# A change to a kernel

A Trainium2 kernel in raw Bass. Each change is traced through the code before it is run; then its result is given, and at the end why.

## The inputs

From the reference program:

~~~python
D_MODEL = 1024
BATCH = 1
SEQ = 256
DEPTH = 2
DIFF_HEADS = 4
DIFF_HEAD_DIM = 64
DIFF_V_DIM = 2 * DIFF_HEAD_DIM
DIFF_WIDTH = DIFF_HEADS * DIFF_V_DIM
WIN_HEADS = 8
WIN_KV_HEADS = 2
WIN_GROUP = WIN_HEADS // WIN_KV_HEADS
WIN_HEAD_DIM = 64
WIN_WIDTH = WIN_HEADS * WIN_HEAD_DIM
WINDOW = 128
BLOCK = 128
REL_BUCKETS = 32
REL_MAX_DIST = 128
TOTAL_HEADS = DIFF_HEADS + WIN_HEADS
C_DQ = DIFF_HEADS * 2 * DIFF_HEAD_DIM
C_DK = DIFF_HEADS * 2 * DIFF_HEAD_DIM
C_DV = DIFF_WIDTH
C_WQ = WIN_WIDTH
C_WK = WIN_KV_HEADS * WIN_HEAD_DIM
C_WV = WIN_KV_HEADS * WIN_HEAD_DIM
C_GATE = 2 * D_MODEL
IN_COLS = C_DQ + C_DK + C_DV + C_WQ + C_WK + C_WV + C_GATE
IN_SPLITS = (C_DQ, C_DQ + C_DK, C_DQ + C_DK + C_DV, C_DQ + C_DK + C_DV + C_WQ,
             C_DQ + C_DK + C_DV + C_WQ + C_WK, C_DQ + C_DK + C_DV + C_WQ + C_WK + C_WV)
N_GROUPS = 4
EXPERTS_PER_GROUP = 8
N_EXPERTS = N_GROUPS * EXPERTS_PER_GROUP
TOP_K = 2
EXPERT_HIDDEN = 512
MOE_BLOCK = 128
RMS_EPS = 1e-6
def setup_inputs(seed: int = 0) -> dict:
    key = jax.random.key(seed)
    ks = jax.random.split(key, 20)
    def nrm(k, shape, s):
        return jax.random.normal(k, shape, jnp.float32) * s
    L, D, F, E = DEPTH, D_MODEL, EXPERT_HIDDEN, N_EXPERTS
    return {
        'x': nrm(ks[0], (BATCH, SEQ, D), 1.0),
        'w_in': nrm(ks[1], (L, D, IN_COLS), D ** -0.5),
        'diff_lambda': nrm(ks[2], (L, 4, DIFF_HEAD_DIM), 0.1),
        'diff_subln': 1.0 + nrm(ks[3], (L, DIFF_V_DIM), 0.02),
        'win_sink': nrm(ks[4], (L, WIN_HEADS), 0.5),
        'w_branch_diff': nrm(ks[5], (L, DIFF_WIDTH, D), DIFF_WIDTH ** -0.5),
        'w_branch_win': nrm(ks[6], (L, WIN_WIDTH, D), WIN_WIDTH ** -0.5),
        'w_out': nrm(ks[7], (L, D, D), D ** -0.5),
        'rel_bias': nrm(ks[8], (REL_BUCKETS, TOTAL_HEADS), 0.5),
        'norm_mix': 1.0 + nrm(ks[9], (L, D), 0.02),
        'norm_ffn': 1.0 + nrm(ks[10], (L, D), 0.02),
        'w_router_group': nrm(ks[11], (L, D, N_GROUPS), D ** -0.5),
        'b_router_group': nrm(ks[12], (L, N_GROUPS), 0.01),
        'w_router_expert': nrm(ks[13], (L, D, E), D ** -0.5),
        'b_router_expert': nrm(ks[14], (L, E), 0.01),
        'w_exp_gate': nrm(ks[15], (L, E, D, F), D ** -0.5),
        'w_exp_up': nrm(ks[16], (L, E, D, F), D ** -0.5),
        'w_exp_down': nrm(ks[17], (L, E, F, D), F ** -0.5),
        'norm_final': 1.0 + nrm(ks[18], (D,), 0.02),
    }
def setup_inputs(seed=0):
    import zlib
    import numpy as np
    out = dict(_drawn_inputs(seed))
    spreads = {}
    factors = {'win_sink': 8.0, 'b_router_group': 2.926, 'norm_final': 8.506, 'b_router_expert': 3.342}
    for name, (base, spread) in spreads.items():
        noise = np.random.default_rng([zlib.crc32(name.encode()), seed]).standard_normal(out[name].shape)
        drawn = base * np.exp(spread * noise) if base else spread * noise
        out[name] = __import__('jax').numpy.asarray(drawn.astype(out[name].dtype))
    for name, factor in factors.items():
        out[name] = (out[name] * factor).astype(out[name].dtype)
    return out
~~~

## The kernel

This version passes the check below. Parts that the changes do not touch are left out, as marked.

~~~python
import math
from contextlib import ExitStack
import concourse.bass as bass
import numpy as np
from concourse import mybir
F32 = mybir.dt.float32
I32 = mybir.dt.int32
U32 = mybir.dt.uint32
ALU = mybir.AluOpType
ACT = mybir.ActivationFunctionType
AX = mybir.AxisListType
P = 128
DEPTH, S, D = 2, 256, 1024
TT = S // P
KD = D // P
DH, WH, KVH, HD = 4, 8, 2, 64
DW = DH * 2 * HD
WINDOW, BUCKETS = 128, 32
HEADS = DH + WH
GROUPS, PER_GROUP = 4, 8
E = GROUPS * PER_GROUP
F = 512
KF = F // P
SCALE = HD ** -0.5
EPS = 1e-6
NEG = -1e30
C_DQ, C_DK, C_DV, C_WQ = 0, DW, 2 * DW, 3 * DW
C_WKV = 4 * DW
C_GATE = C_WKV + 2 * KVH * HD
IN_COLS = C_GATE + 2 * D
REL = 2 * S - 1
SPAN = 3 * P
RING = 6
UNITS_MIX = 12
QUAD = 4
QUADS = E // QUAD
TURNS_MIX = UNITS_MIX // RING
TURNS_QUAD = 3 * QUAD // RING
TURNS_FIRST = 1
LATE_TURNS = 2
TURNS_LAYER = TURNS_MIX + TURNS_FIRST + TURNS_QUAD * (QUADS - 1)
UNIT = KD * 512
SLOTS = 32
ROUNDS = S // SLOTS
ITEMS = DH + WH // 2
GATE_TILES = 2 * KD
RG = 8
RW = RG + E
X_LOADED = 3
QKV_OUT = 17
EARLY = 15
QKV_ACT = (QKV_OUT + 1) // 2
QKV_DVE = QKV_OUT // 2
ADDS_MIX = 2 * TT
ADDS_LAYER = ADDS_MIX + QUADS * 2 * TT
DVE_STEPS_MIX = 53
T_ID, T_TRI, T_ONES, T_IOTA = 0, P, 2 * P, 3 * P
T_GROUP = T_IOTA + S
T_LI = T_GROUP + E
T_OMLI = T_LI + DEPTH
T_W = T_OMLI + DEPTH
def lambda_init(layer):
    return 0.8 - 0.6 * math.exp(-0.3 * layer)
def shape_tables():
    t = np.zeros((P, T_W), np.float32)
    i = np.arange(P)
    t[i, T_ID + i] = 1.0
    t[:, T_TRI:T_TRI + P] = i[:, None] < i[None, :]
    t[:, T_ONES:T_ONES + P] = 1.0
    t[:, T_IOTA:T_IOTA + S] = 1 + np.arange(S)
    t[:, T_GROUP:T_GROUP + E] = 1 + np.arange(E) // PER_GROUP
    for layer in range(DEPTH):
        t[:, T_LI + layer] = lambda_init(layer)
        t[:, T_OMLI + layer] = 1.0 - lambda_init(layer)
    hot = np.zeros((BUCKETS + 1, REL), np.float32)
    half, exact = BUCKETS // 2, BUCKETS // 4
# ... lines 77 to 90 left out
def build(nc, A, out):
    ds = bass.ds
    with ExitStack() as ctx:
        def sb(name, shape, dt=F32):
            return ctx.enter_context(nc.sbuf_tensor(name, shape, dt))
        def pb(name, shape):
            return ctx.enter_context(nc.psum_tensor(name, shape, F32))
        def sem(name):
            return ctx.enter_context(nc.semaphore(name))
        ring = sb("ring", [P, RING, 8, 512])
        late = sb("late", [P, 2 * UNIT + HEADS * SPAN])
        tab = sb("tab", [P, T_W])
        gain_mix = sb("gain_mix", [P, D])
        gain_ffn = sb("gain_ffn", [P, D])
        sub_g = sb("sub_g", [P, DEPTH])
        sinks = sb("sinks", [P, DEPTH, WH])
        lam2 = sb("lam2", [P, DEPTH, 2])
        neg_lam = sb("neg_lam", [P, DEPTH])
        w_r = sb("w_r", [P, DEPTH, KD, RW])
        b_r = sb("b_r", [P, DEPTH, RW])
        relx = sb("relx", [BUCKETS + 1, HEADS])
        eps_c = sb("eps_c", [P, 1])
        warm = sb("warm", [P, 1])
        x = sb("x", [P, TT, D])
        h = sb("h", [P, TT, D])
        hT = sb("hT", [P, KD, S])
        ss = sb("ss", [P, TT])
        rs = sb("rs", [P, TT])
        kdup = sb("kdup", [P, KVH, S])
        wv = sb("wv", [P, TT, KVH * HD])
# ... lines 121 to 124 left out
        sinkexp = sb("sinkexp", [P, 2, 4])
        rec = sb("rec", [P, 2, 4])
        lg = sb("lg", [P, TT, RW])
        masked = sb("masked", [P, TT, E])
# ... lines 129 to 140 left out
        def view(name, tensor, start, shape, rows=P):
            pattern = "p " + " ".join("abcd"[:len(tensor.shape) - 1]) + " -> p (" + " ".join("abcd"[:len(tensor.shape) - 1]) + ")"
            flat = tensor[...].rearrange(pattern) if len(tensor.shape) > 2 else tensor[...]
            flat = flat[0:rows, start:start + math.prod(shape)]
            if len(shape) == 1:
                return flat
            names = "abcd"[:len(shape)]
            return flat.rearrange("p (" + " ".join(names) + ") -> p " + " ".join(names),
                                  **dict(zip(names, shape)))
# ... lines 150 to 163 left out
        junk = (view("junk_mix", hT, 0, (D,)), view("junk_ffn", gates, g2, (D,)))
        lamp = view("lamp", late, UNIT // 2 + DH * S, (DEPTH, 4, HD))
        xg = view("xg", gates, 0, (KD, P))
        ys = view("ys", gates, D, (D,))
# ... lines 168 to 177 left out
        o_wsel = view("o_wsel", gates, g2 + 1728, (TT, SLOTS))
        ident = tab[:, T_ID:T_ID + P]
        tri = tab[:, T_TRI:T_TRI + P]
        ones = tab[:, T_ONES:T_ONES + P]
        iota = tab[:, T_IOTA:T_IOTA + S]
        hot = gates[:, 0, :, :].rearrange("p a b -> p (a b)")[0:BUCKETS + 1, 0:REL]
        f_sb = gates[:, 0, :, :].rearrange("p a b -> p (a b)")[0:HEADS, 1024:1024 + REL]
# ... lines 185 to 188 left out
        scratch = nc.dram_tensor("bias_scratch", (HEADS, 2 * S), F32)
        bias_src_in = sem("bias_src_in")
        tab_in = sem("tab_in")
        const_in = sem("const_in")
        x_in = [sem(f"x_in{t}") for t in range(TT)]
        slot_in = [sem(f"slot_in{i}") for i in range(RING)]
        late_in = [sem(f"late_in_{n}") for n in ("gate", "up", "down")]
        gu_free = sem("gu_free")
        down_free = sem("down_free")
        norm_step = sem("norm_step")
        wkv_in = sem("wkv_in")
        gain_mix_in = sem("gain_mix_in")
        gain_ffn_in = sem("gain_ffn_in")
        gain_free = sem("gain_free")
        bias_row = sem("bias_row")
        bias_row_sb = sem("bias_row_sb")
        bias_out = sem("bias_out")
        bias_in = sem("bias_in")
        lam_sums = sem("lam_sums")
        lam_exp = sem("lam_exp")
        pre_step = sem("pre_step")
        eps_ready = sem("eps_ready")
        x_added = sem("x_added")
        squared = sem("squared")
        root_ready = sem("root_ready")
        h_ready = sem("h_ready")
        hT_psum = sem("hT_psum")
        hT_act = sem("hT_act")
        hT_dve = sem("hT_dve")
        proj_done = sem("proj_done")
        proj_act = sem("proj_act")
        proj_dve = sem("proj_dve")
        gates_ready = sem("gates_ready")
# ... lines 222 to 273 left out
        def fl(a, pair):
            return a[:, 2 * pair:2 * pair + 2, :].rearrange("p a b -> p (a b)")
        def kn(s):
            return ring[:, s, :, :]
        def kw(s):
            return ring[:, s, :, :].rearrange("p k n -> p (k n)").rearrange("p (k n) -> p k n", k=KF)
        BIAS_SRC, CONSTS = 3, 4
        block = ctx.enter_context(nc.Block())
        @block.sync
        def _(sp):
            for t in range(TT):
                sp.dma_start(x[:, t, :], A["x"].rearrange("b (t p) d -> p (b t) d", p=P)[:, t, :]).then_inc(x_in[t], 16)
            MIX_PROJ = QKV_OUT + GATE_TILES
            proj_last = [4, 8, 13, QKV_OUT] + [QKV_OUT + 4 * (i + 1) for i in range(4)]
            with sp.Fori(0, DEPTH) as l:
                def expert(index, where, i):
                    name = ("w_exp_gate", "w_exp_up", "w_exp_down")[i]
                    s = 3 * where + i
                    if where == 2:
                        dst, arrives = (late_down if i == 2 else late_gu[:, i, :, :]), late_in[i]
                    else:
                        dst, arrives = (kw(s) if i == 2 else kn(s)), slot_in[s]
                    order = "o (k p) n -> p (o k) n" if i == 2 else "o (p k) n -> p (o k) n"
                    return sp.dma_start(dst, A[name].rearrange("l e a b -> (l e) a b")[
                        ds(index, 1), :, :].rearrange(order, p=P)).then_inc(arrives, 16)
                sp.wait_ge(gain_free, l * 2 + 1)
                sp.dma_start(gain_mix[:, :], A["norm_mix"][ds(l, 1), :].broadcast_to((P, D))).then_inc(gain_mix_in, 16)
                sp.wait_ge(tab_in, 16)
                sp.wait_ge(bias_src_in, 16 * BIAS_SRC)
                cols = [C_DQ, C_DK, C_DV, C_WQ] + [C_GATE + 512 * i for i in range(4)]
                for u, c in enumerate(cols):
                    if u < RING:
                        sp.wait_ge(down_free if u % 3 == 2 else gu_free, l * E + (u // 3 + 1))
                        sp.sem_inc(sp_marks, 1)
                    else:
                        sp.wait_ge(proj_done, l * MIX_PROJ + proj_last[u - RING])
                    sp.dma_start(kn(u % RING), A["w_in"][ds(l, 1), :, c:c + 512].rearrange(
                        "o (k p) n -> p (o k) n", p=P)).then_inc(slot_in[u % RING], 16)
                    if u == 1:
                        sp.dma_start(wkv[:, :, :], A["w_in"][ds(l, 1), :, C_WKV:C_GATE].rearrange(
                            "o (k p) n -> p (o k) n", p=P)).then_inc(wkv_in, 16)
                    if u == 3:
                        sp.dma_start(gain_ffn[:, :], A["norm_ffn"][ds(l, 1), :].broadcast_to((P, D))).then_inc(gain_ffn_in, 16)
                for u, name in ((8, "w_branch_diff"), (9, "w_branch_win")):
                    sp.wait_ge(proj_done, l * MIX_PROJ + proj_last[u - RING])
                    sp.dma_start(kw(u % RING), A[name][ds(l, 1), :, :].rearrange(
                        "o (k p) n -> p (o k) n", p=P)).then_inc(slot_in[u % RING], 16)
                for u, c in ((10, 0), (11, 512)):
                    sp.wait_ge(proj_done, l * MIX_PROJ + proj_last[u - RING])
                    sp.dma_start(kn(u % RING), A["w_out"][ds(l, 1), :, c:c + 512].rearrange(
                        "o (k p) n -> p (o k) n", p=P)).then_inc(slot_in[u % RING], 16)
                sp.wait_ge(proj_done, l * MIX_PROJ + proj_last[6])
# ... lines 326 to 349 left out
                with sp.Fori(0, E // 2 - 3) as pair:
                    for odd in range(2):
# ... lines 352 to 358 left out
                        expert(index, odd, 2)
            sp.wait_ge(gain_free, DEPTH * 2 + 1)
            sp.dma_start(gain_mix[:, :], A["norm_final"].unsqueeze(0).broadcast_to((P, D))).then_inc(gain_mix_in, 16)
            out_v = out.rearrange("b (t p) d -> p (b t) d", p=P)
            for t in range(TT):
                sp.wait_ge(h_ready, DEPTH * (2 * TT) + t + 1)
                sp.dma_start(out_v[:, t, :], h[:, t, :]).then_inc(y_out, 16)
            sp.wait_ge(y_out, TT * 16)
        @block.gpsimd
        def _(pool):
            pool.memset(eps_c[:, :], EPS).then_inc(eps_ready, 1)
            pool.memset(w_r[:, :, :, GROUPS:RG], 0.0).then_inc(router_pad, 1)
            pool.memset(b_r[:, :, GROUPS:RG], NEG).then_inc(router_pad, 1)
            pool.dma_start(lamp[:, :, :, :],
                           A["diff_lambda"].unsqueeze(0).broadcast_to((P, DEPTH, 4, HD))).then_inc(const_in, 16)
            pool.dma_start(sub_g[:, :], A["diff_subln"].rearrange("l p -> p l"), allow_slow_non_contiguous=True).then_inc(const_in, 16)
            pool.dma_start(sinks[:, :, :], A["win_sink"].unsqueeze(0).broadcast_to((P, DEPTH, WH))).then_inc(const_in, 16)
            pool.dma_start(b_r[:, :, RG:RW],
                           A["b_router_expert"].unsqueeze(0).broadcast_to((P, DEPTH, E))).then_inc(const_in, 16)
            pool.wait_ge(bias_row_sb, 1)
            pool.dma_start(scratch.ap()[:, 0:REL], f_sb).then_inc(bias_out, 16)
            pool.wait_ge(bias_out, 16)
            spread = bass.AP(scratch, 0, [[1, P], [2 * S, HEADS], [1, SPAN]])
            pool.dma_start(bias_t[:, :, :], spread).then_inc(bias_in, 16)
            for l in range(DEPTH):
                pool.dma_start(w_r[:, l, :, 0:GROUPS],
                               A["w_router_group"][l].rearrange("(p k) n -> p k n", p=P)).then_inc(router_in, 16)
                pool.dma_start(w_r[:, l, :, RG:RW],
                               A["w_router_expert"][l].rearrange("(p k) n -> p k n", p=P)).then_inc(router_in, 16)
            pool.dma_start(b_r[:, :, 0:GROUPS],
                           A["b_router_group"].unsqueeze(0).broadcast_to((P, DEPTH, GROUPS))).then_inc(router_in, 16)
            for l in range(1, DEPTH):
                pool.wait_ge(proj_done, l * (QKV_OUT + GATE_TILES) + 1)
                pool.dma_start(bias_t[:, :, :], spread).then_inc(bias_in, 16)
        @block.tensor
        def _(pe):
            pe.wait_ge(bias_src_in, 16 * BIAS_SRC)
            pe.matmul(psA[0:HEADS, 0, 0:REL], relx[:, :], hot, start=True, stop=True).then_inc(bias_row, 1)
            pe.wait_ge(tab_in, 16)
            def transposes(l, norm, t):
                pe.wait_ge(h_ready, l * (2 * TT) + (norm * TT + t + 1))
                dst = psT if t == 0 else psO
                for b in range(2):
                    for k in range(4):
                        i = pe.transpose(dst[:, b, k * P:(k + 1) * P], h[:, t, (4 * b + k) * P:(4 * b + k + 1) * P], ident)
                    i.then_inc(hT_psum, 1)
            def hT_copied(l, norm, t):
                pe.wait_ge(hT_act, l * (2 * TT) + (norm * TT + t + 1))
                pe.wait_ge(hT_dve, l * (2 * TT) + (norm * TT + t + 1))
            def proj_bank_free(l, n):
                m = n - 2
                if m < 0:
                    return
                if m < QKV_OUT and m % 2:
                    pe.wait_ge(proj_dve, l * QKV_DVE + (m // 2 + 1))
                else:
                    done = m // 2 + 1 if m < QKV_OUT else QKV_ACT + m - QKV_OUT + 1
                    pe.wait_ge(proj_act, l * (QKV_ACT + GATE_TILES) + done)
            def slot_loaded(l, u):
                pe.wait_ge(slot_in[u % RING], l * (16 * TURNS_LAYER) + 16 * (u // RING + 1))
            def feature_tile(l, n, w):
                proj_bank_free(l, n)
                for k in range(KD):
                    i = pe.matmul(psA[:, n % 2, 0:S], w[:, k, :], hT[:, k, :], start=(k == 0), stop=(k == KD - 1))
                return i.then_inc(proj_done, 1)
            def token_tile(l, n, t, w, width):
                proj_bank_free(l, n)
                for k in range(KD):
                    i = pe.matmul(psA[:, n % 2, 0:width], hT[:, k, t * P:(t + 1) * P], w[:, k, :],
                                  start=(k == 0), stop=(k == KD - 1))
                return i.then_inc(proj_done, 1)
# ... lines 430 to 442 left out
            def turn_weights(l, i):
                pe.wait_ge(a_ready, l * ITEMS + (i + 1))
                if i:
                    pe.wait_ge(aT_ready, l * ITEMS + i)
                comps = 1 if i < DH else 2
                for c in range(comps):
                    for kt in range(TT):
                        for qt in range(TT):
                            m = pe.transpose(psT[:, c, kt * S + qt * P:kt * S + (qt + 1) * P],
                                             p_s[:, i % 2, c, qt, kt * P:(kt + 1) * P], ident)
                m.then_inc(aT_psum, 1)
# ... lines 454 to 467 left out
            def sum_squares(l, pair):
                pe.wait_ge(o_squared, l * DH + 2 * pair + 2)
                if pair:
                    pe.wait_ge(oss_read, l + 1)
                pe.matmul(psO[:, 1, :], ones, fl(osq, pair), start=True, stop=True).then_inc(oss_done, 1)
            def expert_up(x_cols, gu):
                for k in range(KD):
                    for g in range(4):
                        m = pe.matmul(psT[SLOTS * g:SLOTS * (g + 1), 0, 0:2 * P], x_cols(k),
                                      gu[:, :, k, g * P:(g + 1) * P], start=(k == 0), stop=(k == KD - 1))
                return m
            def expert_down(dn):
                for j in range(KF):
                    for g in range(4):
                        m = pe.matmul(psT[SLOTS * g:SLOTS * (g + 1), 1, 0:S], hidT[:, SLOTS * j:SLOTS * (j + 1)],
                                      dn[:, j, g * S:(g + 1) * S], start=(j == 0), stop=(j == KF - 1))
                return m
            over = pe.alloc_register("over_rounds_pe")
            pe.reg_mov(over, 0)
            with pe.Fori(0, DEPTH) as l:
# ... lines 488 to 546 left out
                def wout(t, half):
                    slot_loaded(l, 10 + half)
                    if t:
                        pe.wait_ge(x_added, l * ADDS_LAYER + (X_LOADED + half + 1))
                    for k in range(KD):
                        m = pe.matmul(psS[:, half, :], mT[:, k, t * P:(t + 1) * P], kn((10 + half) % RING)[:, k, :],
                                      start=(k == 0), stop=(k == KD - 1))
                    m.then_inc(wout_done, 1)
                def router(t, ks):
                    hT_copied(l, 1, t)
                    for k in ks:
                        m = pe.matmul(psA[:, t, 0:RW], hT[:, k, t * P:(t + 1) * P],
                                      w_r[:, ds(l, 1), k, :].rearrange("p o n -> p (o n)"), start=(k == 0), stop=(k == KD - 1))
                    if k == KD - 1:
                        m.then_inc(logits_done, 1)
                pe.wait_ge(m_ready, l * KD + KD)
                pe.wait_ge(router_in, 16 * (2 * DEPTH + 1))
                pe.wait_ge(router_pad, 2)
                wout(0, 0)
# ... lines 566 to 676 left out
        def _(act):
            def square_row(l, norm, t, added):
                act.wait_ge(x_added, added + 2 * t)
                act.activation(junk[norm], x[:, t, :], ACT.Square, accum_out=ss[:, t:t + 1]).then_inc(squared, 1)
                act.wait_ge(squared, l * (2 * TT) + (norm * TT + t + 1))
                act.activation(rs[:, t:t + 1], ss[:, t:t + 1], ACT.Sqrt, bias=eps_c[:, :], scale=1.0 / D).then_inc(root_ready, 1)
            def copy_hT(l, norm, t):
                act.wait_ge(hT_psum, l * 8 + (norm * 4 + 2 * t + 1))
                src = psT if t == 0 else psO
                act.activation(hT[:, 0:4, t * P:(t + 1) * P], src[:, 0, :].rearrange("p (k s) -> p k s", k=4),
                               ACT.Copy).then_inc(hT_act, 1)
            def exps(l, i):
                act.wait_ge(max_ready, l * ITEMS + (i + 1))
                b = i % 2
                for c in range(2):
                    for t in range(TT):
                        n = 2 * c + t
                        m = act.activation(p_s[:, b, c, t, :], p_s[:, b, c, t, :], ACT.Exp, bias=nmx[:, b, n:n + 1],
                                           accum_out=sums[:, b, n:n + 1])
                if i >= DH:
                    hd = 2 * (i - DH)
                    for c in range(2):
                        m = act.activation(sinkexp[:, b, 2 * c:2 * c + 2], nmx[:, b, 2 * c:2 * c + 2], ACT.Exp,
                                           bias=sinks[:, ds(l, 1), hd + c])
                m.then_inc(p_ready, 1)
            act.dma_start(tab[:, :], A["tables"]).then_inc(tab_in, 16)
            act.dma_start(hot, A["hot"]).then_inc(bias_src_in, 16)
            act.dma_start(relx[0:BUCKETS, :], A["rel_bias"]).then_inc(bias_src_in, 16)
            act.dma_start(relx[BUCKETS:BUCKETS + 1, :], A["window_row"]).then_inc(bias_src_in, 16)
            act.wait_ge(eps_ready, 1)
            act.activation(warm[:, :], eps_c[:, :], ACT.Sqrt)
            for t in range(TT):
                act.wait_ge(x_in[t], 16)
                act.sem_inc(x_added, 1 + t * (X_LOADED - 2))
                square_row(0, 0, t, X_LOADED - 2)
            act.wait_ge(lam_sums, 1)
            act.activation(lam2[:, :, :], lam2[:, :, :], ACT.Exp).then_inc(lam_exp, 1)
            over = act.alloc_register("over_rounds_act")
            act.reg_mov(over, 0)
            with act.Fori(0, DEPTH) as l:
                for t in range(TT):
                    copy_hT(l, 0, t)
                outs = ([qkT[:, i, :] for i in range(8)] + [None] + [wv[:, t, :] for t in range(TT)]
                        + [dv[:, t, :] for t in range(TT)] + [qkT[:, 8 + i, :] for i in range(4)])
                for n in range(0, QKV_OUT, 2):
                    if n == EARLY + 1:
                        exps(l, 0)
                    act.wait_ge(proj_done, l * (QKV_OUT + GATE_TILES) + (n + 1))
                    if outs[n] is None:
                        for kv in range(KVH):
                            for half in range(2):
                                m = act.activation(kdup[HD * half:HD * half + HD, kv, :], psA[HD * kv:HD * kv + HD, 0, 0:S], ACT.Copy)
                    else:
                        w = outs[n].shape[-1]
                        m = act.activation(outs[n], psA[:, 0, 0:w], ACT.Copy)
                    m.then_inc(proj_act, 1)
                for i in range(ITEMS):
                    if i:
                        exps(l, i)
                    if i == DH + 1:
                        act.wait_ge(oss_done, l * 2 + 2)
                        act.activation(fl(osq, 0), fl(osq, 0), ACT.Sqrt, bias=eps_c[:, :], scale=1.0 / (2 * HD))
                        act.activation(fl(osq, 1), psO[:, 1, :], ACT.Sqrt, bias=eps_c[:, :],
                                       scale=1.0 / (2 * HD)).then_inc(oss_root, 1)
                    for c in range(2):
# ... lines 742 to 745 left out
                        if c == 0:
                            comps = 1 if i < DH else 2
                            act.wait_ge(aT_psum, l * ITEMS + (i + 1))
                            act.activation(aT[:, 0:comps, :, :].rearrange("p c t s -> p c (t s)"), psT[:, 0:comps, :],
                                           ACT.Copy).then_inc(aT_ready, 1)
                    if i < DH:
                        act.wait_ge(o_ready, l * ITEMS + (i + 1))
                        act.activation(osq[:, i, :], odT[:, i, :], ACT.Square).then_inc(o_squared, 1)
                    if i == 2:
                        act.wait_ge(oss_done, l * 2 + 1)
                        act.activation(fl(osq, 0), psO[:, 1, :], ACT.Copy).then_inc(oss_read, 1)
                for t in range(TT):
                    square_row(l, 1, t, l * ADDS_LAYER + (X_LOADED + 2))
# ... lines 759 to 761 left out
                for t in range(TT):
                    m = act.activation(h[:, t, :], h[:, t, :], ACT.Copy, scale=rs[:, t:t + 1])
                m.then_inc(h_scaled, 1)
                for t in range(TT):
                    act.wait_ge(logits_sb, l * (2 * TT) + (t + 1))
                    act.activation(g_top[:, t, :], lg[:, t, 0:RG], ACT.Exp, bias=small[:, 0, t:t + 1],
                                   accum_out=small[:, 1, t:t + 1]).then_inc(router_exp, 1)
                act.wait_ge(logits_sb, l * (2 * TT) + 2 * TT)
                act.activation(small[:, 2, :], small[:, 2, :], ACT.Exp).then_inc(router_exp, 1)
                act.wait_ge(count_ready, l + 1)
                act.sem_inc(act_marks, 1)
                with act.Fori(0, QUADS) as q:
                    lq = act.snap(l * QUADS + q)
                    act.wait_ge(xg_psum, lq * 2 + 1)
                    act.activation(xg[:, 0:4, :], psS[:, 0, :].rearrange("p (k s) -> p k s", k=4), ACT.Copy).then_inc(xg_act, 1)
                    act.wait_ge(xg_psum, lq * 2 + 2)
                    act.activation(wT[:, :], psO[:, 1, 0:S], ACT.Copy).then_inc(wT_ready, 1)
                    for j in range(QUAD):
                        act.wait_ge(gu_done, lq * QUAD + (j + 1))
                        act.activation(sg[:, :], psT[:, 0, 0:P], ACT.Silu).then_inc(sg_ready, 1)
                        act.wait_ge(hidT_psum, lq * QUAD + (j + 1))
                        act.activation(hidT[:, :], psO[:, 0, 0:P], ACT.Copy).then_inc(hidT_ready, 1)
                        act.wait_ge(down_done, lq * QUAD + (j + 1))
                        for g in range(2):
# ... lines 786 to 789 left out
                        with act.If(count > SLOTS):
                            with act.Fori(1, ROUNDS) as r:
                                with act.If(count > r * SLOTS):
                                    o = act.snap(over)
                                    act.wait_ge(over_pe, o * 8 + 1)
                                    act.activation(o_xg[:, :, :].rearrange("p k s -> p (k s)"), psS[:, 0, 0:KD * SLOTS], ACT.Copy)
                                    act.activation(o_wT[:, :], psO[0:SLOTS, 1, 0:S], ACT.Copy).then_inc(over_act, 1)
                                    act.wait_ge(over_pe, o * 8 + 2)
                                    act.activation(sg[:, :], psT[:, 0, 0:P], ACT.Silu).then_inc(over_act, 1)
                                    act.wait_ge(over_pe, o * 8 + 3)
                                    act.activation(hidT[:, :], psO[:, 0, 0:P], ACT.Copy).then_inc(over_act, 1)
                                    act.wait_ge(over_pe, o * 8 + 4)
                                    for g in range(4):
                                        m = act.activation(o_ys[:, g * S:(g + 1) * S], psT[SLOTS * g:SLOTS * (g + 1), 1, 0:S], ACT.Copy)
                                    m.then_inc(over_act, 1)
                                    act.reg_add(over, over, 1)
# ... lines 806 to 809 left out
                        with act.Else():
                            act.nop()
                act.activation(warm[:, :], eps_c[:, :], ACT.Sqrt)
                nl = act.snap(l + 1)
                for t in range(TT):
                    square_row(nl, 0, t, nl * ADDS_LAYER + (X_LOADED - 2))
        @block.vector
        def _(dve):
            class Steps:
                def __init__(self, semaphore, base):
                    self.semaphore, self.base, self.n = semaphore, base, 0
                def then(self, ins):
                    self.n += 1
                    ins.then_inc(self.semaphore, 1)
                    dve.wait_ge(self.semaphore, self.base + self.n)
                def then_alone(self, ins):
                    self.then(ins)
                    dve.sem_inc(dve_marks, 1)
            def norm_rows(l):
                dve.wait_ge(gain_mix_in, l * 16 + 16)
                st = Steps(norm_step, l * TT)
                for t in range(TT):
                    dve.wait_ge(root_ready, l * (2 * TT) + (t + 1))
                    st.then(dve.reciprocal(rs[:, t:t + 1], rs[:, t:t + 1]))
                    dve.scalar_tensor_tensor(h[:, t, :], x[:, t, :], rs[:, t:t + 1], gain_mix[:, :], ALU.mult,
                                             ALU.mult).then_inc(h_ready, 1)
            dve.sem_inc(gain_free, 1)
            dve.sem_inc(gu_free, 2)
            dve.sem_inc(down_free, 2)
            pre = Steps(pre_step, 0)
            norm_rows(0)
            dve.wait_ge(bias_row, 1)
            dve.tensor_copy(f_sb, psA[0:HEADS, 0, 0:REL]).then_inc(bias_row_sb, 1)
            dve.wait_ge(tab_in, 16)
            dve.wait_ge(const_in, 16 * CONSTS)
            for l in range(DEPTH):
                for i in range(2):
                    pre.then(dve.tensor_tensor(lamp[:, l, 2 * i, :], lamp[:, l, 2 * i, :], lamp[:, l, 2 * i + 1, :], ALU.mult))
                    m = dve.tensor_reduce(lam2[:, l, i:i + 1], lamp[:, l, 2 * i, :], AX.X, ALU.add)
            m.then_inc(lam_sums, 1)
            dve.wait_ge(lam_exp, 1)
            pre.then(dve.tensor_tensor(neg_lam[:, :], lam2[:, :, 1], lam2[:, :, 0], ALU.subtract))
            pre.then(dve.tensor_tensor(neg_lam[:, :], neg_lam[:, :], tab[:, T_LI:T_LI + DEPTH], ALU.subtract))
            pre.then(dve.tensor_tensor(sub_g[:, :], sub_g[:, :], tab[:, T_OMLI:T_OMLI + DEPTH], ALU.mult))
            def copy_hT(l, norm, t):
                dve.wait_ge(hT_psum, l * 8 + (norm * 4 + 2 * t + 2))
                src = psT if t == 0 else psO
                dve.tensor_copy(hT[:, 4:8, t * P:(t + 1) * P],
                                src[:, 1, :].rearrange("p (k s) -> p k s", k=4)).then_inc(hT_dve, 1)
            def backwards(head, heads, t):
                last = SPAN - 1 - (1 - t) * P
                step = SPAN if heads > 1 else 0
                return bass.AP(late, 2 * UNIT + head * SPAN + last, [[2 * UNIT + HEADS * SPAN, P], [step, 2], [-1, S]])
            def logits_out(l, i, st):
                b = i % 2
                dve.wait_ge(scores_done, l * ITEMS + (i + 1))
                for t in range(TT):
                    bias = backwards(i, 1, t) if i < DH else backwards(DH + 2 * (i - DH), 2, t)
                    m = dve.scalar_tensor_tensor(p_s[:, b, :, t, :], psS[:, :, t * S:(t + 1) * S], SCALE, bias,
                                                 ALU.mult, ALU.add)
                m.then_inc(scores_read, 1)
                dve.wait_ge(scores_read, l * ITEMS + (i + 1))
                st.then(dve.tensor_reduce(mx[:, b, :], p_s[:, b, :, :, :].rearrange("p c t s -> p (c t) s"), AX.X, ALU.max))
                if i >= DH:
                    hd = 2 * (i - DH)
                    st.then(dve.tensor_tensor(mx[:, b, :].rearrange("p (c t) -> p c t", c=2),
                                              mx[:, b, :].rearrange("p (c t) -> p c t", c=2),
                                              sinks[:, ds(l, 1), hd:hd + 2].rearrange("p o c -> p (o c)").unsqueeze(2)
                                              .broadcast_to((P, 2, TT)), ALU.max))
                dve.tensor_scalar(nmx[:, b, :], mx[:, b, :], -1.0, None, ALU.mult).then_inc(max_ready, 1)
            def weights(l, i, st):
                b = i % 2
                dve.wait_ge(p_ready, l * ITEMS + (i + 1))
                if i >= DH:
                    st.then(dve.tensor_tensor(sums[:, b, :], sums[:, b, :], sinkexp[:, b, :], ALU.add))
                st.then(dve.reciprocal(rec[:, b, :], sums[:, b, :]))
                if i < DH:
                    st.then(dve.tensor_scalar(rec[:, b, 2:4], rec[:, b, 2:4], neg_lam[:, ds(l, 1)], None, ALU.mult))
                    for t in range(TT):
                        m = dve.tensor_scalar(p_s[:, b, 1, t, :], p_s[:, b, 1, t, :], rec[:, b, 2 + t:3 + t], None, ALU.mult)
                    st.then(m)
                    for t in range(TT):
                        m = dve.scalar_tensor_tensor(p_s[:, b, 0, t, :], p_s[:, b, 0, t, :], rec[:, b, t:t + 1],
                                                     p_s[:, b, 1, t, :], ALU.mult, ALU.add)
                else:
                    v = p_s[:, b, :, :, :].rearrange("p c t s -> p (c t) s")
                    m = dve.tensor_tensor(v, v, rec[:, b, :].unsqueeze(2).broadcast_to((P, 4, S)), ALU.mult)
                m.then_inc(a_ready, 1)
            over = dve.alloc_register("over_rounds_dve")
            dve.reg_mov(over, 0)
            with dve.Fori(0, DEPTH) as l:
                st = Steps(dve_step, dve.snap(l * DVE_STEPS_MIX))
                for t in range(TT):
                    copy_hT(l, 0, t)
                outs = ([qkT[:, i, :] for i in range(8)] + [None] + [wv[:, t, :] for t in range(TT)]
                        + [dv[:, t, :] for t in range(TT)] + [qkT[:, 8 + i, :] for i in range(4)])
                for n in range(1, QKV_OUT, 2):
                    if n == EARLY:
                        dve.wait_ge(bias_in, l * 16 + 16)
                        logits_out(l, 0, st)
                    dve.wait_ge(proj_done, l * (QKV_OUT + GATE_TILES) + (n + 1))
                    w = outs[n].shape[-1]
                    dve.tensor_copy(outs[n], psA[:, 1, 0:w]).then_inc(proj_dve, 1)
                for i in range(ITEMS):
                    weights(l, i, st)
                    if i + 1 < ITEMS:
                        logits_out(l, i + 1, st)
                    if i > DH:
                        dve.wait_ge(oss_root, l + 1)
                        for head in {DH + 1: (0,), DH + 2: (1,), DH + 3: (2, 3)}[i]:
                            st.then(dve.reciprocal(osq[:, head, :], osq[:, head, :]))
                            m = dve.scalar_tensor_tensor(odT[:, head, :], odT[:, head, :], sub_g[:, ds(l, 1)], osq[:, head, :],
                                                         ALU.mult, ALU.mult)
                        if i == ITEMS - 1:
                            m.then_inc(od_ready, 1)
                    dve.wait_ge(av_done, l * ITEMS + (i + 1))
# ... lines 926 to 928 left out
                for c in range(KD):
                    dve.wait_ge(branch_done, l * KD + (c + 1))
                    dve.scalar_tensor_tensor(mtmp[:, c % 2, :, :], gates[:, :, c, :], 1.0,
                                             psA[:, c % 2, :].rearrange("p (b s) -> p b s", b=2),
                                             ALU.add, ALU.mult).then_inc(branch_read, 1)
                    dve.wait_ge(branch_read, l * KD + (c + 1))
                    dve.tensor_tensor(mT[:, c, :], mtmp[:, c % 2, 0, :], mtmp[:, c % 2, 1, :], ALU.add).then_inc(m_ready, 1)
                dve.wait_ge(gain_ffn_in, l * 16 + 16)
                def by_feature(a, order, half):
                    return a.rearrange("q " + order + " -> q p k", k=KD)[:, half * (P // 2):(half + 1) * (P // 2), :]
                for t in range(TT):
                    for half in range(2):
                        n = 2 * t + half + 1
                        dve.wait_ge(wout_done, l * 2 * TT + n)
                        c = slice(half * 512, half * 512 + 512)
                        dve.scalar_tensor_tensor(x[:, t, c], psS[:, half, :], 0.5, x[:, t, c], ALU.mult, ALU.add).then_inc(x_added, 1)
                        dve.wait_ge(x_added, l * ADDS_LAYER + (X_LOADED + n))
                        m = dve.tensor_tensor(by_feature(h[:, t, :], "(k p)", half), by_feature(x[:, t, :], "(p k)", half),
                                              by_feature(gain_ffn[:, :], "(p k)", half), ALU.mult)
                    m.then_inc(h_ready, 1)
                    if t == 0:
# ... lines 950 to 957 left out
                for t in range(TT):
                    dve.wait_ge(logits_done, l * TT + (t + 1))
                    m = dve.scalar_tensor_tensor(lg[:, t, :], psA[:, t, 0:RW], rs[:, t:t + 1],
                                                 b_r[:, ds(l, 1), :].rearrange("p o n -> p (o n)"), ALU.mult, ALU.add)
                st.then_alone(m)
                for t in range(TT):
# ... lines 964 to 984 left out
                st.then(m)
                dve.tensor_tensor(small[:, 2, :], e_top[:, :, 1], e_top[:, :, 0], ALU.subtract).then_inc(logits_sb, 2)
                st.then(dve.tensor_scalar(e_place[:, :, :], e_at[:, :, 0:2], 1.0, None, ALU.add))
                for t in range(TT):
                    for c in range(2):
                        m = dve.tensor_scalar(hot_e[:, t, c, :], iota[:, 0:E], e_place[:, t, c:c + 1], None, ALU.is_equal)
                st.then(m)
                dve.tensor_tensor(mask[:, :, :], hot_e[:, :, 0, :], hot_e[:, :, 1, :], ALU.add).then_inc(mask_ready, 1)
                dve.wait_ge(router_exp, l * (TT + 1) + (TT + 1))
                st.then(dve.tensor_scalar(small[:, 3, :], small[:, 2, :], 1.0, None, ALU.add))
# ... lines 995 to 1012 left out
                with dve.Fori(0, QUADS) as q:
# ... lines 1014 to 1026 left out
                    for j in range(QUAD):
                        dve.wait_ge(sg_ready, lq * QUAD + (j + 1))
                        dve.tensor_tensor(hid[:, :], sg[:, :], psT[:, 0, P:2 * P], ALU.mult).then_inc(hid_ready, 1)
                        dve.wait_ge(down_done, lq * QUAD + (j + 1))
                        for g in (2, 3):
# ... lines 1032 to 1035 left out
                        with dve.If(count > SLOTS):
                            with dve.Fori(1, ROUNDS) as r:
                                with dve.If(count > r * SLOTS):
# ... lines 1039 to 1047 left out
                                    dve.wait_ge(over_act, o * 4 + 2)
                                    dve.tensor_tensor(hid[:, :], sg[:, :], psT[:, 0, P:2 * P], ALU.mult).then_inc(over_dve, 1)
                                    for t in range(TT):
                                        for half in range(2):
                                            dve.wait_ge(over_pe, o * 8 + (5 + 2 * t + half))
                                            c = slice(half * 512, half * 512 + 512)
                                            dve.tensor_tensor(x[:, t, c], x[:, t, c], psA[:, half, :], ALU.add).then_inc(over_dve, 1)
                                    dve.wait_ge(over_dve, o * 6 + 6)
                                    dve.reg_add(over, over, 1)
# ... lines 1057 to 1062 left out
                    for t in range(TT):
                        for half in range(2):
                            dve.wait_ge(comb_done, lq * (2 * TT) + (2 * t + half + 1))
                            c = slice(half * 512, half * 512 + 512)
                            dve.tensor_tensor(x[:, t, c], x[:, t, c], psA[:, half, :], ALU.add).then_inc(x_added, 1)
                    dve.wait_ge(x_added, l * ADDS_LAYER + q * (2 * TT) + (ADDS_MIX + 2 * TT + X_LOADED))
                    dve.sem_inc(dve_marks, 1)
                norm_rows(dve.snap(l + 1))
_INS = ["x", "w_in", "diff_lambda", "diff_subln", "win_sink", "w_branch_diff", "w_branch_win", "w_out", "rel_bias",
        "norm_mix", "norm_ffn", "w_router_group", "b_router_group", "w_router_expert", "b_router_expert",
        "w_exp_gate", "w_exp_up", "w_exp_down", "norm_final"]
def kernel(**inputs):
# ... lines 1075 to 1078 left out
    tables, hot, window_row = shape_tables()
    for name, a in [(n, inputs[n]) for n in _INS] + [("tables", tables), ("hot", hot), ("window_row", window_row)]:
        a = np.ascontiguousarray(a)
        arrays[f"in_{name}_dram"] = a
        aps[name] = nc.dram_tensor(f"in_{name}_dram", a.shape, mybir.dt.from_np(a.dtype), kind="ExternalInput").ap()
    out = nc.dram_tensor("out_0_dram", (1, S, D), F32, kind="ExternalOutput").ap()
# ... lines 1085 to 1088 left out
~~~

## The check

Each version is built for the chip and then run in the instruction-level simulator with its race detector on. The run must end, and the outputs must be finite and agree with the reference within bounds. A version can fail by a data race, a semaphore race, a deadlock, NaN or inf, wrong values, a read of memory that it has not written, or a refusal by the build. The simulator fills memory that was never written with NaN and refuses most reads of bytes that still belong to an earlier tile.

## Change 1, to the kernel above

~~~diff
--- before.py
+++ after.py
@@ -53,7 +53,7 @@
 QKV_DVE = QKV_OUT // 2
 ADDS_MIX = 2 * TT
 ADDS_LAYER = ADDS_MIX + QUADS * 2 * TT
-DVE_STEPS_MIX = 53
+DVE_STEPS_MIX = 55
 T_ID, T_TRI, T_ONES, T_IOTA = 0, P, 2 * P, 3 * P
 T_GROUP = T_IOTA + S
 T_LI = T_GROUP + E
@@ -105,7 +105,8 @@
         sub_g = sb("sub_g", [P, DEPTH])
         sinks = sb("sinks", [P, DEPTH, WH])
         lam2 = sb("lam2", [P, DEPTH, 2])
-        neg_lam = sb("neg_lam", [P, DEPTH])
+        lam_e = sb("lam_e", [P, 2])
+        neg_lam = sb("neg_lam", [P, 1])
         w_r = sb("w_r", [P, DEPTH, KD, RW])
         b_r = sb("b_r", [P, DEPTH, RW])
         relx = sb("relx", [BUCKETS + 1, HEADS])
@@ -206,6 +207,7 @@
         bias_in = sem("bias_in")
         lam_sums = sem("lam_sums")
         lam_exp = sem("lam_exp")
+        sub_ready = sem("sub_ready")
         pre_step = sem("pre_step")
         eps_ready = sem("eps_ready")
         x_added = sem("x_added")
@@ -283,6 +285,8 @@
         def _(sp):
             for t in range(TT):
                 sp.dma_start(x[:, t, :], A["x"].rearrange("b (t p) d -> p (b t) d", p=P)[:, t, :]).then_inc(x_in[t], 16)
+                if t == 0:
+                    sp.dma_start(tab[:, :], A["tables"]).then_inc(tab_in, 16)
             MIX_PROJ = QKV_OUT + GATE_TILES
             proj_last = [4, 8, 13, QKV_OUT] + [QKV_OUT + 4 * (i + 1) for i in range(4)]
             with sp.Fori(0, DEPTH) as l:
@@ -298,8 +302,7 @@
                         ds(index, 1), :, :].rearrange(order, p=P)).then_inc(arrives, 16)
                 sp.wait_ge(gain_free, l * 2 + 1)
                 sp.dma_start(gain_mix[:, :], A["norm_mix"][ds(l, 1), :].broadcast_to((P, D))).then_inc(gain_mix_in, 16)
-                sp.wait_ge(tab_in, 16)
-                sp.wait_ge(bias_src_in, 16 * BIAS_SRC)
+                sp.wait_ge(x_in[TT - 1], 16)
                 cols = [C_DQ, C_DK, C_DV, C_WQ] + [C_GATE + 512 * i for i in range(4)]
                 for u, c in enumerate(cols):
                     if u < RING:
@@ -375,6 +378,13 @@
             pool.dma_start(sinks[:, :, :], A["win_sink"].unsqueeze(0).broadcast_to((P, DEPTH, WH))).then_inc(const_in, 16)
             pool.dma_start(b_r[:, :, RG:RW],
                            A["b_router_expert"].unsqueeze(0).broadcast_to((P, DEPTH, E))).then_inc(const_in, 16)
+            pool.wait_ge(const_in, 16 * CONSTS)
+            pool.wait_ge(tab_in, 16)
+            for l in range(DEPTH):
+                for i in range(2):
+                    pool.tensor_tensor(lamp[:, l, 2 * i, :], lamp[:, l, 2 * i, :], lamp[:, l, 2 * i + 1, :],
+                                       ALU.mult).then_inc(pre_step, 1)
+            pool.tensor_tensor(sub_g[:, :], sub_g[:, :], tab[:, T_OMLI:T_OMLI + DEPTH], ALU.mult).then_inc(sub_ready, 1)
             pool.wait_ge(bias_row_sb, 1)
             pool.dma_start(scratch.ap()[:, 0:REL], f_sb).then_inc(bias_out, 16)
             pool.wait_ge(bias_out, 16)
@@ -699,18 +709,20 @@
                         m = act.activation(sinkexp[:, b, 2 * c:2 * c + 2], nmx[:, b, 2 * c:2 * c + 2], ACT.Exp,
                                            bias=sinks[:, ds(l, 1), hd + c])
                 m.then_inc(p_ready, 1)
-            act.dma_start(tab[:, :], A["tables"]).then_inc(tab_in, 16)
+            act.wait_ge(eps_ready, 1)
+            act.activation(warm[:, :], eps_c[:, :], ACT.Sqrt)
             act.dma_start(hot, A["hot"]).then_inc(bias_src_in, 16)
             act.dma_start(relx[0:BUCKETS, :], A["rel_bias"]).then_inc(bias_src_in, 16)
             act.dma_start(relx[BUCKETS:BUCKETS + 1, :], A["window_row"]).then_inc(bias_src_in, 16)
-            act.wait_ge(eps_ready, 1)
-            act.activation(warm[:, :], eps_c[:, :], ACT.Sqrt)
             for t in range(TT):
                 act.wait_ge(x_in[t], 16)
                 act.sem_inc(x_added, 1 + t * (X_LOADED - 2))
                 square_row(0, 0, t, X_LOADED - 2)
-            act.wait_ge(lam_sums, 1)
-            act.activation(lam2[:, :, :], lam2[:, :, :], ACT.Exp).then_inc(lam_exp, 1)
+            act.wait_ge(pre_step, DEPTH * 2)
+            for l in range(DEPTH):
+                for i in range(2):
+                    act.activation(lamp[:, l, 2 * i + 1, :], lamp[:, l, 2 * i, :], ACT.Copy,
+                                   accum_out=lam2[:, l, i:i + 1]).then_inc(lam_sums, 1)
             over = act.alloc_register("over_rounds_act")
             act.reg_mov(over, 0)
             with act.Fori(0, DEPTH) as l:
@@ -720,6 +732,9 @@
                         + [dv[:, t, :] for t in range(TT)] + [qkT[:, 8 + i, :] for i in range(4)])
                 for n in range(0, QKV_OUT, 2):
                     if n == EARLY + 1:
+                        act.wait_ge(lam_sums, DEPTH * 2)
+                        act.activation(lam_e[:, :], lam2[:, ds(l, 1), :].rearrange("p o c -> p (o c)"),
+                                       ACT.Exp).then_inc(lam_exp, 1)
                         exps(l, 0)
                     act.wait_ge(proj_done, l * (QKV_OUT + GATE_TILES) + (n + 1))
                     if outs[n] is None:
@@ -836,21 +851,9 @@
             dve.sem_inc(gain_free, 1)
             dve.sem_inc(gu_free, 2)
             dve.sem_inc(down_free, 2)
-            pre = Steps(pre_step, 0)
             norm_rows(0)
             dve.wait_ge(bias_row, 1)
             dve.tensor_copy(f_sb, psA[0:HEADS, 0, 0:REL]).then_inc(bias_row_sb, 1)
-            dve.wait_ge(tab_in, 16)
-            dve.wait_ge(const_in, 16 * CONSTS)
-            for l in range(DEPTH):
-                for i in range(2):
-                    pre.then(dve.tensor_tensor(lamp[:, l, 2 * i, :], lamp[:, l, 2 * i, :], lamp[:, l, 2 * i + 1, :], ALU.mult))
-                    m = dve.tensor_reduce(lam2[:, l, i:i + 1], lamp[:, l, 2 * i, :], AX.X, ALU.add)
-            m.then_inc(lam_sums, 1)
-            dve.wait_ge(lam_exp, 1)
-            pre.then(dve.tensor_tensor(neg_lam[:, :], lam2[:, :, 1], lam2[:, :, 0], ALU.subtract))
-            pre.then(dve.tensor_tensor(neg_lam[:, :], neg_lam[:, :], tab[:, T_LI:T_LI + DEPTH], ALU.subtract))
-            pre.then(dve.tensor_tensor(sub_g[:, :], sub_g[:, :], tab[:, T_OMLI:T_OMLI + DEPTH], ALU.mult))
             def copy_hT(l, norm, t):
                 dve.wait_ge(hT_psum, l * 8 + (norm * 4 + 2 * t + 2))
                 src = psT if t == 0 else psO
@@ -884,7 +887,7 @@
                     st.then(dve.tensor_tensor(sums[:, b, :], sums[:, b, :], sinkexp[:, b, :], ALU.add))
                 st.then(dve.reciprocal(rec[:, b, :], sums[:, b, :]))
                 if i < DH:
-                    st.then(dve.tensor_scalar(rec[:, b, 2:4], rec[:, b, 2:4], neg_lam[:, ds(l, 1)], None, ALU.mult))
+                    st.then(dve.tensor_scalar(rec[:, b, 2:4], rec[:, b, 2:4], neg_lam[:, :], None, ALU.mult))
                     for t in range(TT):
                         m = dve.tensor_scalar(p_s[:, b, 1, t, :], p_s[:, b, 1, t, :], rec[:, b, 2 + t:3 + t], None, ALU.mult)
                     st.then(m)
@@ -910,6 +913,10 @@
                     dve.wait_ge(proj_done, l * (QKV_OUT + GATE_TILES) + (n + 1))
                     w = outs[n].shape[-1]
                     dve.tensor_copy(outs[n], psA[:, 1, 0:w]).then_inc(proj_dve, 1)
+                dve.wait_ge(lam_exp, l + 1)
+                dve.wait_ge(sub_ready, 1)
+                st.then(dve.tensor_tensor(neg_lam[:, :], lam_e[:, 1:2], lam_e[:, 0:1], ALU.subtract))
+                st.then(dve.tensor_tensor(neg_lam[:, :], neg_lam[:, :], tab[:, ds(T_LI + l, 1)], ALU.subtract))
                 for i in range(ITEMS):
                     weights(l, i, st)
                     if i + 1 < ITEMS:
~~~

### Trace

1. The diff, in order.
   - `DVE_STEPS_MIX` goes from 53 to 55; it is the base of `dve_step`.
   - `neg_lam` shrinks from [P, DEPTH] to [P, 1]; `lam_e` [P, 2] is new.
   - Semaphore `sub_ready` is new.
   - SP issues the `tab` load, after `x[:, 0, :]`.
   - SP drops its waits on `tab_in` and `bias_src_in`, and waits for `x_in[1]` instead.
   - Pool waits for `const_in` 64 and `tab_in` 16, then runs four products in `lamp` (`pre_step`) and one on `sub_g` (`sub_ready`).
   - ACT moves its warm-up ahead of its DMAs and loses the `tab` DMA; it sums with four Copy activations into `lam2` (`lam_sums`).
   - ACT computes `lam_e` in each layer (`lam_exp`).
   - DVE loses its preamble, including waits on `tab_in`, `const_in` and `lam_exp`.
   - The scalar in `weights` becomes `neg_lam[:, :]`; DVE builds `neg_lam` in each layer with two steps.

2. Step count. `Steps` waits for `base + n`, with base `l * DVE_STEPS_MIX`. The passing body has 53 steps, by its constant. The new code adds exactly two `st.then` calls per layer, outside any conditional, so there are 55. Layer 0 ends at 55 and layer 1 starts with base 55. The added steps precede the first `weights`, and within a layer every later `n` moves by two with the increments. Some step lines are left out, but the diff does not touch them. The count is consistent.

3. The `tab` load. PE still has `pe.wait_ge(tab_in, 16)` before its transposes. Pool waits for `tab_in` before reading `T_OMLI`. DVE no longer waits for it directly. Is the DVE read of `tab[:, ds(T_LI + l, 1)]` covered? It follows `dve.wait_ge(sub_ready, 1)`; that increment is attached to a Pool instruction after Pool's `tab_in` wait. The later `iota` reads follow in DVE order. Only one DMA increments `tab_in`, so 16 means all the data has landed, as the Trainium skill's DMA page states. Closed.

4. The SP waits removed. Were they protecting memory? The DMAs behind them write `ring`, `wkv` and `gain_ffn`. `hot` and `f_sb` are cut from `gates`, `relx` and `tab` are tensors of their own, and the ring targets do not touch them. The first two ring turns are still gated by `gu_free` and `down_free`, which DVE raises by 2. The definition of `wkv` is left out. The bytes protected by the removed waits were `tab`, `hot` and `relx`, none of them read by SP. PE keeps its own `bias_src_in` wait for 48 before its matmul. The new `x_in[1]` wait is met by one earlier SP DMA. No cycle arises.

5. Pool's new work. `const_in` receives four DMAs of 16: `lamp`, `sub_g`, `sinks` and the expert columns of `b_r`. The wait is for 64, so it needs all of them. The products have fp32 SBUF operands of [P, 64] and [P, 2], which GpSimd may access. The four products touch disjoint rows: layer 0 writes rows 0 and 2 and reads 1 and 3, and layer 1 does the same in its own rows. Each is in place on identical elements. The skill's warning about Pool instructions not being a barrier between the Q7 cores concerns reading partitions written by another core; here each core reads its own partitions, and the inputs come from waited DMAs. Fine.
   Deadlock: both waits depend only on DMAs issued without waiting for Pool. `bias_row_sb` comes next; DVE produces it after `norm_rows(0)` and `bias_row`, neither needing Pool beyond `eps_ready`, raised at Pool's start. ACT's DMAs of `hot` and `relx` now follow `eps_ready`, which is also available at once. No cycle.

6. ACT's sums. `act.wait_ge(pre_step, DEPTH * 2)` waits for 4, and only Pool's four products raise `pre_step` now. The DVE `Steps(pre_step, 0)` is gone, so there are no mixed increments. Each Copy reads row `2 * i` and writes row `2 * i + 1`; Pool's last read of that row is ordered by the same wait. `accum_out` sums along the free dimension, which the skill's activation-table page gives for any function. It yields four separate [P, 1] entries of `lam2`. Each raises `lam_sums`, reaching 4.

7. Is `lamp` overwritten too early? It occupies `late` elements 3072 to 3583; the tensors sharing that space are partly left out. Previously DVE waited for `lam_exp` before the layer. Now a DVE projection copy in layer 0 can run before DVE's own wait. Could it beat the sums? `proj_done` 1 follows the hT wait, which needs `hT_act`; ACT issues `copy_hT` behind the four Copy activations. The PSUM page says ScalarE's queue is strict FIFO. A further chain is `act.wait_ge(lam_sums, DEPTH * 2)` at n = 16, before `exps(0, 0)` and hence before `p_ready`, `weights`, `aT` and all attention outputs. The printed offset is `UNIT // 2 + DH * S`, but the views of those arrays are not printed, so the exact overlap stays open. Nothing printed shows an early writer of those bytes.

8. `lam_e`. At n = 16 ACT waits for `lam_sums` 4, so the dynamic read `lam2[:, ds(l, 1), :]` is covered whichever row it takes. It raises `lam_exp` to 1, then 2. DVE waits for `l + 1`: 1 and 2. Could the layer 1 write overtake the layer 0 read? DVE waits for completion of the first subtract through `st.then`, long before it gives layer 0's later outputs and layer 1's `h_ready`. ACT's layer 1 copies depend on those. Closed by the `dve.wait_ge` inside `then`.

9. `neg_lam`. The first subtract gives exp(sum 1) minus exp(sum 0), and the second subtracts lambda_init for layer l. This equals the old value for column l. The second reads the first's result after a wait, and `weights` reads it after another. For layer 1's overwrite, the last layer 0 reader is the `st.then` at i = 3, already waited for. `[P, 1]` is a legal pointer scalar. `ds(T_LI + l, 1)` indexes 672 + l; the integer stands left of the loop value, a form not printed elsewhere, so only the builder's handling of that expression is unproven. T_LI = 640 + 32 = 672, and `T_W` is 676, so 673 is in bounds.

10. DVE's dropped `const_in` wait. Which constants did it cover? `logits_out(l, 0, st)` at n = 15 uses no sinks because 0 < DH. Sinks are first read by DVE in `logits_out(l, 4, st)`, inside the item loop after `sub_ready`. ACT's sinks read follows `max_ready` for that item. `b_r` and `sub_g` are read later still. All are behind Pool's wait for 64, through `sub_ready`.

11. Deadlock near n = 15 and 16. DVE at n = 15 waits for `bias_in`, then gives `max_ready` 1. ACT at n = 16 writes `lam_e` without needing DVE, then takes `max_ready` 1. DVE then leaves its copy loop and waits for `lam_exp`, already issued by ACT. Pool's `sub_ready` depends on neither. Nothing circles.

12. PSUM. `psA` bank 0 is read into `f_sb` before DVE's `copy_hT`; PE's first projection still waits for `hT_dve`. Removing the preamble does not alter that order.

13. Weighing. Values, counts and first reads agree. The riskiest access is reuse of `lamp`'s bytes in `late`, held by the `lam_sums` wait before `exps`, with early sharing unseen. The expression `T_LI + l` is a smaller risk. A pass is forecast.

Verdict before the run: it passes the check (chance of passing: 86 in 100).

### Result

The version passed the check.

## Why change 1 passed

A near version deadlocked:

~~~text
DeadlockException: Deadlock detected!
simulate(): machine quiescent with 5 timeline(s) still parked — deadlock:
  The program has branches, so an instruction said to be still to come may never run.
  Core 0: ACT is stuck at I-4602 (FusedRegOps, just before kernel.py:731): lam_sums (Sem125) is 0 and must be >= 4. Nothing found on this core adds to it.
  Core 0: DVE is stuck at I-3582 (EventSemaphore, just before kernel.py:913): lam_exp (Sem126) is 0 and must be >= 1. ACT I-2935 (Activation, kernel.py:731) would add 1, but comes 2 instructions after I-4602, where ACT is stuck.
[cut]
~~~

From that version to this one:

~~~diff
--- before.py
+++ after.py
@@ -719,4 +719,9 @@
                 act.sem_inc(x_added, 1 + t * (X_LOADED - 2))
                 square_row(0, 0, t, X_LOADED - 2)
+            act.wait_ge(pre_step, DEPTH * 2)
+            for l in range(DEPTH):
+                for i in range(2):
+                    act.activation(lamp[:, l, 2 * i + 1, :], lamp[:, l, 2 * i, :], ACT.Copy,
+                                   accum_out=lam2[:, l, i:i + 1]).then_inc(lam_sums, 1)
             over = act.alloc_register("over_rounds_act")
             act.reg_mov(over, 0)
~~~

The change removes DVE's `m.then_inc(lam_sums, 1)` and `pre` steps and spreads the lambda work over three engines. The easiest break was a wait left without its producer.

Here every count has one. Pool's four products raise `pre_step` to 4, which meets `act.wait_ge(pre_step, DEPTH * 2)`. ACT's four Copy activations, each with `.then_inc(lam_sums, 1)`, meet `act.wait_ge(lam_sums, DEPTH * 2)`. That wait orders `lam2` before the Exp. The Exp raises `lam_exp` once per layer, for DVE's `dve.wait_ge(lam_exp, l + 1)`.

The near version lacks the `pre_step` wait and the four Copy activations. Its message says ACT is stuck at I-4602 with `lam_sums` 0, needing 4, and "Nothing found on this core adds to it". DVE waits for `lam_exp`, which ACT I-2935 would add two instructions later. The restored block supplies both the sums in `lam2` and the four increments.

The deciding rule, from the code and the message, is that a `wait_ge` target needs increments that add up to it, from instructions that can run before it. DVE's removed waits on `tab_in` and `const_in` are carried by `sub_ready`: Pool raises it after waiting for `tab_in` 16 and `const_in` 64, and DVE waits for it before reading the lambda column of `tab`.

The trace in hindsight. Step 6 decided it by counting both semaphores; steps 8 and 10 closed the related reads.

Step 4: "The first two ring turns" is false. With `RING = 6`, units 0 to 5 are one turn of two triples; units from 6 wait on `proj_done`. Its list of the DMAs behind the removed waits is incomplete: the expert loads into `late_gu` and `late_down` are behind them too, and no such load is printed before the wait on `proj_last[6]`.

Step 11: "without needing DVE" is false. ACT reaches n = 16 after `proj_done` 15, and the projection at n = 13 already needs `proj_dve` 6. Those copies precede DVE's n = 15, so no cycle follows. In the same step, "already issued by ACT" is unsupported: no printed wait puts ACT's Exp before DVE's wait on `lam_exp`, and that wait covers either order.

Steps 7, 11 and 12 rest partly on left-out lines, PE's order among them. The pass settles, for the simulator, that `ds(T_LI + l, 1)` builds and that reuse of `lamp` raised no race. It settles nothing about the chip.

To carry over. When a computation moves between engines, list each retained or new wait on its semaphores and count the increments that remain before it, leaving out those that went with a removed block.
